# A change to a kernel

A Trainium2 kernel in Tile. Each change is traced through the code before it is run; then its result is given, and at the end why.

## The inputs

From the reference program:

~~~python
D_MODEL = 1024
BATCH = 1
SEQ = 512
DEPTH = 2
EPS = 1e-6
SSD_HEAD_DIM = 64
SSD_INNER = D_MODEL
SSD_HEADS = SSD_INNER // SSD_HEAD_DIM
SSD_GROUPS = 2
SSD_STATE = 128
SSD_CONV = 4
SSD_CHUNK = 128
SSD_XBC = SSD_INNER + 2 * SSD_GROUPS * SSD_STATE
MLA_HEADS = D_MODEL // 128
MLA_NOPE = 128
MLA_ROPE = 64
MLA_V = 128
MLA_Q_LORA = D_MODEL // 2
MLA_KV_LORA = D_MODEL // 4
MLA_QBLOCK = 128
ROPE_THETA = 10000.0
GDN_HEAD_K = 128
GDN_HEAD_V = 128
GDN_V_HEADS = D_MODEL // GDN_HEAD_V
GDN_QK_HEADS = GDN_V_HEADS // 2
GDN_CONV = 4
GDN_CHUNK = 64
GDN_QK = GDN_QK_HEADS * GDN_HEAD_K
GDN_VW = GDN_V_HEADS * GDN_HEAD_V
GDN_QKV = 2 * GDN_QK + GDN_VW
N_BRANCH = 3
D_FF = 4 * D_MODEL
IN_SIZES = (SSD_INNER, SSD_XBC, SSD_HEADS, MLA_Q_LORA, MLA_KV_LORA, MLA_ROPE,
            GDN_QKV, GDN_VW, GDN_V_HEADS, GDN_V_HEADS, N_BRANCH * D_MODEL)
kernel_name = 'hybrid_ssd_mla_gdn_parallel_block'
~~~

The reference program's inputs, by name, type and shape:

~~~text
x: float32 [1, 512, 1024]
positions: int32 [1, 512]
norm1_g: float32 [2, 1024]
w_in: float32 [2, 1024, 9568]
ssd_conv_w: float32 [2, 4, 1536]
ssd_conv_b: float32 [2, 1536]
ssd_dt_bias: float32 [2, 16]
ssd_a_log: float32 [2, 16]
ssd_d: float32 [2, 16]
ssd_norm_g: float32 [2, 1024]
mla_q_norm_g: float32 [2, 512]
mla_w_uq: float32 [2, 512, 1536]
mla_kv_norm_g: float32 [2, 256]
mla_w_ukv: float32 [2, 256, 2048]
gdn_conv_w: float32 [2, 4, 2048]
gdn_dt_bias: float32 [2, 8]
gdn_a_log: float32 [2, 8]
gdn_norm_g: float32 [2, 128]
w_ssd_out: float32 [2, 1024, 1024]
w_mla_out: float32 [2, 1024, 1024]
w_gdn_out: float32 [2, 1024, 1024]
w_out: float32 [2, 1024, 1024]
norm2_g: float32 [2, 1024]
w_up: float32 [2, 1024, 4096]
w_down: float32 [2, 4096, 1024]
final_norm_g: float32 [1024]
~~~

## The kernel

This version passes the check below. Parts that the changes do not touch are left out, as marked.

~~~python
import itertools
from contextlib import ExitStack, contextmanager
import numpy as np
import concourse.bass as bass
import concourse.tile as tile
from concourse import mybir
from concourse._compat import with_exitstack
F32 = mybir.dt.float32
F32R = mybir.dt.float32r
BF16 = mybir.dt.bfloat16
I32 = mybir.dt.int32
AF = mybir.ActivationFunctionType
ALU = mybir.AluOpType
AX = mybir.AxisListType
PSUM = bass.MemoryType.PSUM
DRAM = bass.MemoryType.DRAM
P = 128
S = 512
T = S // P
D = 1024
KD = D // P
EPS = 1e-6
O_SZ, O_XBC, O_DT, O_CQ, O_CKV, O_KR = 0, 1024, 2560, 2576, 3088, 3344
O_GQ, O_GK, O_GV, O_GZ, O_GB, O_GA, O_GATE = 3408, 3920, 4432, 5456, 6480, 6488, 6496
NBLK = 6
HALVES = (slice(0, S // 2), slice(S // 2, S))
PARAMS = ('gdn_conv_w', 'ssd_conv_w', 'ssd_conv_b', 'norm1_g', 'ssd_norm_g', 'mla_q_norm_g', 'mla_kv_norm_g',
          'gdn_norm_g', 'norm2_g')
ROWS = ('ssd_dt_bias', 'gdn_dt_bias', 'ssd_a_log', 'gdn_a_log', 'ssd_d')
# ... lines 30 to 44 left out
    inv = 10000.0 ** (-(np.arange(0, 64, 2).astype(np.float64)) / 64.0)
# ... lines 46 to 50 left out
def hybrid_kernel(ctx, tc, a, out, depth=2, taps=None):
# ... lines 52 to 54 left out
    def mk(pl, shape, dt, tag, bufs=None):
        return pl.tile(shape, dt, tag=tag, name=f"{tag}_{next(uid)}", bufs=bufs)
    def tap(name, ap):
        if taps and name in taps:
            sync.dma_start(taps[name], ap)
    def f32(ap):
        return ap.bitcast(F32)
    def bc_mid(ap, n):
        sh = list(ap.shape)
        return ap.unsqueeze(1).to_broadcast([sh[0], n] + sh[1:])
    def bc_last(ap, n):
        sh = list(ap.shape)
        return ap.unsqueeze(len(sh)).to_broadcast(sh + [n])
    cst = ctx.enter_context(tc.tile_pool(name="cst", bufs=1))
    sp = ctx.enter_context(tc.tile_pool(name="sp", bufs=1))
    wp = ctx.enter_context(tc.tile_pool(name="wp", bufs=4))
    lp = ctx.enter_context(tc.tile_pool(name="lp", bufs=1))
    ps_acc = ctx.enter_context(tc.tile_pool(name="ps_acc", bufs=4, space=PSUM))
    ps_sm = ctx.enter_context(tc.tile_pool(name="ps_sm", bufs=3, space=PSUM))
    dr = ctx.enter_context(tc.tile_pool(name="dr", bufs=1, space=DRAM))
    def acc_bank():
        return mk(ps_acc, [P, 512], F32, "acc")
    def y_bank():
        return mk(ps_sm, [P, 512], F32, "yt", 1)
    def sm_bank():
        return mk(ps_sm, [P, 512], F32, "sm")
    cm = a["cmats"]
    ct = mk(cst, [P, NBLK * P + 80], F32, "ct")
    def blk(i):
        return ct[:, i * P : (i + 1) * P]
# ... lines 85 to 95 left out
    def load_constants():
        sync.dma_start(ct[:, P : NBLK * P], cm[:, P : NBLK * P])
        sync.dma_start(inv_c, cm[:, (NBLK + 2) * P : (NBLK + 2) * P + 2])
        dve.tensor_copy(id_b, ident)
# ... lines 100 to 125 left out
    def split_half(raw, hold=None):
        n = raw.shape[1]
        hi, lo = hold or (mk(wp, [P, n], F32R, "whi"), mk(wp, [P, n], F32R, "wlo"))
        with tc.high_priority():
            act.copy(hi, raw)
            dve.tensor_tensor(lo, raw, f32(hi), ALU.subtract)
        return hi, lo
    def weights(w2d, c0, n, K, hold=None):
        kt = min(1024 // n, K // P)
        step = 512 // n
        for k0 in range(0, K // P, kt):
            raw = mk(wp, [P, kt * n], F32, "wraw", 2)
            sync.dma_start(raw.rearrange("p (k n) -> p k n", n=n),
                           w2d[k0 * P : (k0 + kt) * P, c0 : c0 + n].rearrange("(k p) n -> p k n", p=P))
            for q in range(0, kt, step):
                hi, lo = split_half(raw[:, q * n : (q + step) * n], hold and hold[k0 + q])
                v = lambda x: x.rearrange("p (k n) -> p k n", n=n)
                yield k0 + q, v(hi), v(lo)
    def mm3(o, ah, al, bh, bl, start, stop, more=False):
        pe.matmul(o, ah, bh, start=start, stop=False, skip_group_check=more)
        pe.matmul(o, ah, bl, start=False, stop=False, skip_group_check=more)
        pe.matmul(o, al, bh, start=False, stop=stop, skip_group_check=more)
    def dense_F(gen, cols, K, xh, xl, mid=None, banks=None):
        pss = banks or [acc_bank() for _ in cols]
        last = K // P - 1
        if mid:
            gen = list(gen)
            for i, hf in enumerate(HALVES):
                for ps, c in zip(pss, cols):
                    for k0, wh, wl in gen:
                        for k in range(wh.shape[1]):
                            kk = k0 + k
                            mm3(ps[:, hf], wh[:, k, c], wl[:, k, c], xh[kk][:, hf], xl[kk][:, hf], kk == 0, kk == last)
                if i == 0:
                    mid()
            return pss
        for k0, wh, wl in gen:
            for ps, c in zip(pss, cols):
                for k in range(wh.shape[1]):
                    a_, b_ = wh[:, k, c], wl[:, k, c]
                    mm3(ps[: a_.shape[1], :], a_, b_, xh[k0 + k], xl[k0 + k], k0 + k == 0, k0 + k == last)
        return pss
    def tiles(n):
        return [slice(i, i + P) for i in range(0, n, P)]
    def dense_T(gen, n, K, xh, xl, evac, cols=lambda w: w, mid=None, hook=None):
        pss = [acc_bank()[:, :n] for _ in range(T)]
        last = K // P - 1
        def part(w, ts):
            k0, wh, wl = w
            for t in ts:
                tok = slice(t * P, (t + 1) * P)
                for k in range(wh.shape[1]):
                    kk = k0 + k
                    mm3(pss[t], xh[kk][:, tok], xl[kk][:, tok], cols(wh[:, k, :]), cols(wl[:, k, :]), kk == 0, kk == last)
        if hook:
            gen = list(gen)
            for t in range(T):
                for w in gen:
                    part(w, (t,))
                evac(t, pss[t])
                hook(t)
            return
        if mid:
            lead = [next(gen) for _ in range(4)]
            for w in lead:
                part(w, (0, 1))
            mid()
            for w in lead:
                part(w, (2, 3))
        for w in gen:
            part(w, range(T))
        for t in range(T):
            evac(t, pss[t])
    def split_act(hi, lo, src):
        with tc.high_priority(30):
            act.copy(hi, src)
            dve.tensor_tensor(lo, src, f32(hi), ALU.subtract)
    def split_gain(hi, lo, ps, g):
        act.activation(hi, ps, AF.Copy, scale=g)
        dve.scalar_tensor_tensor(lo, ps, g, f32(hi), ALU.mult, ALU.subtract)
    def rsq(o, ss, scale, eps, exp=None):
        dve.tensor_scalar(o, ss, scale, eps, ALU.mult, ALU.add)
        pool.tensor_tensor(o, o, (exp if exp is not None else nhalf)[:, : o.shape[1]], ALU.pow)
    def silu2(o, x):
        act.activation(o, x, AF.Tanh, scale=0.5)
        dve.scalar_tensor_tensor(o, o, 1.0, x, ALU.add, ALU.mult)
    def hilo_tags(pl, base, n=KD, w=S):
        return ([mk(pl, [P, w], F32R, f"{base}h{k}") for k in range(n)],
                [mk(pl, [P, w], F32R, f"{base}l{k}") for k in range(n)])
    def square(o, x, pl, tag, bufs=2):
        jk = mk(pl, [P, 512], F32, tag, bufs)
        act.activation(jk, x, AF.Square, accum_out=o)
    def row_scale(ss):
        rs = mk(sp, [P, 1], F32, "nrs", 4)
        dve.tensor_tensor(rs, ss[:, 0:1], ss[:, 1:2], ALU.add)
        rsq(rs, rs, 1.0 / D, EPS)
        return rs
    def norm_half(i, xs, ssq, gcol, pl, hs, ls, tag="xr", bufs=4):
        xr = []
        for t in (2 * i, 2 * i + 1):
# ... lines 226 to 235 left out
    def load_params(ly):
        pc = mk(sp, [P, 155], F32, "pc", 2)
        prow = mk(sp, [P, 64], F32, "prow", 2)
        if ly == 0:
            act.dma_start(pc, a["pcols"][ly])
        else:
            sync.dma_start(pc, a["pcols"][ly])
            sync.dma_start(prow, a["prows"][ly].partition_broadcast(P))
        return pc, prow
    h_pool = ExitStack()
    hpl = h_pool.enter_context(tc.tile_pool(name="hp", bufs=1, reuse_waits="tile"))
# ... lines 247 to 249 left out
    def in_order(start):
        last = {}
        for i in nc.cur_bb.bb.instructions[start:]:
            if i.engine in last:
                tc.add_manual_dep(i, last[i.engine], mybir.DependencyInfo(mybir.DependencyClass.NoSync, mybir.DependencyReason.DATA),
                                  reason="in_order")
            last[i.engine] = i.name
        return [next(i for i in reversed(nc.cur_bb.bb.instructions) if i.engine == e.engine) for e in (act, dve)]
# ... lines 258 to 262 left out
    def spin(n):
        for i in range(n):
            pe.matmul(ps_warm, warm[:, :P], warm, start=True, stop=True)
# ... lines 266 to 273 left out
    def load_x(t):
        for i in range(2):
            hf = slice(i * 512, (i + 1) * 512)
            sync.dma_start(xt[:, t, hf], xsrc[t * P : (t + 1) * P, hf])
    def load_w(i):
        sync.dma_start(raws[i].rearrange("p (k n) -> p k n", n=512),
                       a["w_in"][0][2 * i * P : (2 * i + 2) * P, O_CQ : O_CQ + 512].rearrange("(k p) n -> p k n", p=P))
    def squares(t):
        for i in range(2):
            square(ssq[t][:, i : i + 1], xt[:, t, i * 512 : (i + 1) * 512], hpl, "hj")
        rs[t] = row_scale(ssq[t])
    def scale(t):
        xr[t] = mk(hpl, [P, D], F32, "xr", 4)
        dve.tensor_scalar(xr[t], xt[:, t], rs[t], None, ALU.mult)
    def split_w(*ks):
        for k in ks:
            hi, lo = split_half(raws[k // 2][:, k % 2 * 512 : k % 2 * 512 + 512], hold[k])
            first[k] = hi, lo
    def turn(g):
        banks = [sm_bank() for _ in range(3)] + [y_bank()]
        tok = HALVES[g]
        for b in range(4):
            for q in range(2):
                for j in range(2):
                    c = q * 256 + j * P
                    pe.transpose(banks[b][:, c : c + P], xr[2 * g + j][:, (b + 4 * q) * P : (b + 4 * q + 1) * P], ident)
        def put(*ks):
            for k in ks:
                split_gain(xh[k][:, tok], xl[k][:, tok], banks[k % 4][:, k // 4 * 256 : k // 4 * 256 + 256], params[0][:, 124 + k : 125 + k])
        piece[g] = put
    def products(ts, *ks):
        for k in ks:
            for t in ts:
                tok = slice(t * P, (t + 1) * P)
                mm3(cq_ps[t], xh[k][:, tok], xl[k][:, tok], *first[k], k == 0, k == KD - 1)
# ... lines 309 to 346 left out
    for ly in range(depth):
# ... lines 348 to 354 left out
        def behind():
            with ExitStack() as es:
                for i in ends if ly == 0 else ():
                    es.enter_context(tc.issue_after(i))
                yield
# ... lines 360 to 368 left out
            def second_half():
                norm_half(1, [xt[:, t] for t in range(T)], ssq, lambda k: col(g_n1 + k), xpl, xh, xl)
# ... lines 371 to 373 left out
        ml = mp.enter_context(tc.tile_pool(name="ml", bufs=1, reuse_waits="tile"))
# ... lines 375 to 423 left out
        def cum_rows(pl):
# ... lines 425 to 436 left out
            W = mk(pl, [P, T, P], F32R, "cw")
            M = mk(pl, [P, T, 4, P], F32R, "cm")
# ... lines 439 to 448 left out
        def seg_exp(pl, o, t, h0):
            w = mk(pl, [P, P], F32R, "sg", 2)
            dve.tensor_scalar(w, f32(cum[0][:, t]), sel[:, h0 // 4 : h0 // 4 + 1], None, ALU.mult)
            ps = sm_bank()
            pe.matmul(ps, w, cum[1][:, t].rearrange("p i l -> p (i l)"), start=True, stop=True)
            of = o.rearrange("p i l -> p (i l)")
            act.activation(of, ps, AF.Relu, scale=-1.0)
            act.activation(of, of, AF.Exp, scale=-1.0)
        mixed = [None] * KD
        def out_proj(w2d, br, yh, yl, pl, part=range(4)):
            for dp in part:
                tg = []
                for ps in dense_F(weights(w_in, O_GATE + br * D + dp * 256, 256, D), tiles(256), D, xh, xl):
                    t_ = mk(pl, [P, S], F32, "cva", 2)
                    act.activation(t_, ps, AF.Tanh, scale=0.5)
                    tg.append(t_)
                for j, ps in enumerate(dense_F(weights(w2d, dp * 256, 256, D), tiles(256), D, yh, yl)):
                    d = 2 * dp + j
                    if mixed[d] is None:
                        mixed[d] = mk(lp, [P, S], F32, "mix", 8)
                        dve.scalar_tensor_tensor(mixed[d], tg[j], 1.0, ps, ALU.add, ALU.mult)
                    else:
                        dve.scalar_tensor_tensor(tg[j], tg[j], 1.0, ps, ALU.add, ALU.mult)
                        dve.tensor_tensor(mixed[d], mixed[d], tg[j], ALU.add)
# ... lines 473 to 491 left out
        def ck_out(t, ps):
            act.copy(ck_tok[t], ps[:, :256])
            dve.tensor_copy(kr[:, t], bc_mid(ps[:, 256:320], 2))
            dve.tensor_copy(sv[:, t], ps[:, 320:352])
# ... lines 496 to 499 left out
        def rope(src):
            sw_ = mk(lp, [P, S], F32, "mix", 8)
            for i in range(4):
                act.dma_start(sw_[32 * i : 32 * i + 32], src[32 * (i ^ 1) : 32 * (i ^ 1) + 32])
            ta = mk(lp, [P, S], F32, "mix", 8)
            dve.tensor_tensor(ta, src, cosT, ALU.mult)
            dve.tensor_tensor(sw_, sw_, sinT, ALU.mult)
            dve.tensor_tensor(ta, ta, sw_, ALU.add)
            return ta
        kd = mk(lp, [P, S], F32, "mix", 8)
        ps = sm_bank()
        for t in range(T):
            pe.transpose(ps[:, t * P : (t + 1) * P], kr[:, t].rearrange("p i n -> p (i n)"), ident)
        act.copy(kd, ps)
        kpe = rope(kd)
        kph = mk(ml, [P, S], F32R, "kph")
        kps = mk(ml, [P, S], F32R, "kps")
        act.copy(kph, kpe)
        act.copy(kps[:64], kpe[:64])
        dve.tensor_tensor(kps[64:], kpe[64:], f32(kph[64:]), ALU.subtract)
        pts = [mk(ml, [P, S], F32R, f"pt{i}") for i in range(2)]
# ... lines 521 to 525 left out
        scale = (128 + 64) ** -0.5
        yh, yl = hilo_tags(lp, "y")
        for hp in range(4):
            def q_weights():
                for k0 in (0, 2):
# ... lines 531 to 533 left out
                    for k in range(2):
# ... lines 535 to 538 left out
                        pv = lambda x: x[:, 256:].rearrange("p (h n) -> p h n", h=2)
                        act.copy(nv(hi), rv[:, :, :P])
                        act.copy(pv(hi), rv[:, :, P:])
                        dve.tensor_tensor(nv(lo), rv[:, :, :P], f32(nv(hi)), ALU.subtract)
                        dve.tensor_tensor(pv(lo), rv[:, :, P:], f32(pv(hi)), ALU.subtract)
                        yield k0 + k, hi.unsqueeze(1), lo.unsqueeze(1)
            *pq, pp = dense_F(q_weights(), tiles(384), 512, cqh, cql)
            def head_tiles(pss, nm, c=None):
                res = []
                for ps in pss:
                    hi = mk(ml, [P, S], F32R, nm + "h", 3)
                    lo = mk(ml, [P, S], F32R, nm + "l", 3)
                    if c is None:
                        split_act(hi, lo, ps)
                    else:
                        act.mul(hi, ps, c)
                        dve.scalar_tensor_tensor(lo, ps, c, f32(hi), ALU.mult, ALU.subtract)
                    res.append((hi, lo))
                return res
            qs = head_tiles(pq, "q", scale)
            qp = mk(ml, [P, S], F32, "qp")
            act.mul(qp, pp, scale)
# ... lines 561 to 565 left out
            for j in range(2):
                half, other = (slice(64 * i, 64 * i + 64) for i in (j, 1 - j))
                act.copy(qps[j][half], qr[half])
                dve.tensor_tensor(qpl[j][half], qr[half], f32(qps[j][half]), ALU.subtract)
                act.copy(qps[j][other], qd[other])
            wkv = list(weights(a["mla_w_ukv"][ly], hp * 512, 512, 256))
            with tc.high_priority(30):
                ks = head_tiles(dense_F(wkv, [slice(0, P), slice(256, 256 + P)], 256, ckh, ckl), "k")
            vs = [[mk(ml, [P, T, P], F32R, nm, 2) for nm in ("vh", "vl")] for _ in range(2)]
            def ev(t, ps):
                for j in range(2):
                    split_act(*(x[:, t, :] for x in vs[j]), ps[:, j * P : (j + 1) * P])
            dense_T(wkv, 256, 256, ckh, ckl, ev, lambda w: w.rearrange("p (h n) -> p h n", h=2)[:, :, P:])
            for j in range(2):
                qh, ql = qs[j]
                kh, kl = ks[j]
                pn = []
                for t in range(T):
# ... lines 584 to 586 left out
                    o = ps[:, :n]
                    pe.matmul(o, qh[:, tok], kh[:, :n], start=True, stop=False)
                    pe.matmul(o, qh[:, tok], kl[:, :n], start=False, stop=False)
                    pe.matmul(o, ql[:, tok], kh[:, :n], start=False, stop=False)
                    pe.matmul(o, qps[j][:, tok], kps[:, :n], start=False, stop=False)
                    pe.matmul(o, qpl[j][:, tok], kph[:, :n], start=False, stop=False)
                    pe.matmul(ps[:, t * P : n], id_b, am_b[:, : n - t * P], start=False, stop=True)
                    n = (t + 1) * P
                    o = ps[:, :n]
                    mx = mk(sp, [P, 1], F32, "mx", 8)
                    dve.tensor_reduce(mx, o, AX.X, ALU.max, negate=True)
                    pt_ = mk(ml, [P, (t + 1) * P], F32, f"pn{t}", 2)
                    sm = mk(sp, [P, 1], F32, "sme", 8)
                    act.activation(pt_[:, :n], o, AF.Exp, bias=mx, accum_out=sm)
                    dve.reciprocal(sm, sm)
                    dve.tensor_scalar(pt_[:, :n], pt_[:, :n], sm, None, ALU.mult)
                    pn.append(pt_)
                po = y_bank()
                for kbs in ((0,), (1,), (3, 2)):
# ... lines 606 to 611 left out
                    if len(kbs) == 1:
# ... lines 613 to 615 left out
                        parts = [(kbs[0], kbs[0] * P, 0)]
                    else:
                        th, tl = pts
                        split_act(th[:, P:], tl[:, P:], ps[:, :n])
                        parts = [(2, 2 * P, 2 * P), (3, 2 * P, 0)]
                    for kb, c0, c in parts:
                        v_h, v_l = (x[:, kb, :] for x in vs[j])
                        o = po[:, c0:]
                        w = S - c0
                        pe.matmul(o, v_h, th[:, c : c + w], start=kb == 0, stop=False)
                        pe.matmul(o, v_h, tl[:, c : c + w], start=False, stop=False)
                        pe.matmul(o, v_l, th[:, c : c + w], start=False, stop=kb == T - 1)
                split_act(yh[2 * hp + j], yl[2 * hp + j], po)
                tap(f"oT{2 * hp + j}", f32(yh[2 * hp + j]))
            if hp == 0:
                dec, ndec, beta, dtq, dsk, g24 = step_sizes()
        mp.close()
        y_mla = (yh, yl)
        def conv_silu(pl, ps, taps_, bias, o):
            acc = mk(pl, [P, S], F32, "cva", 2)
            with tc.high_priority():
                if bias is None:
                    act.activation(acc, ps, AF.Copy, scale=taps_[3])
                else:
                    act.activation(acc, ps, AF.Identity, scale=taps_[3], bias=bias)
                for d in (1, 2, 3):
                    dve.scalar_tensor_tensor(acc[:, d:], ps[:, : S - d], taps_[3 - d], acc[:, d:], ALU.mult, ALU.add)
                silu2(o, acc)
        def silu_T(pl, c0, o):
            dense_T(weights(w_in, c0, 512, D), 512, D, xh, xl, lambda t, ps: silu2(o[:, t, :], ps))
        bp = ExitStack()
        br = bp.enter_context(tc.tile_pool(name="br", bufs=1, reuse_waits="tile"))
        def ssd_group(g, yh, yl):
            h0 = 8 * g
            xs = mk(br, [P, T, 512], F32, "tok", 5)
            z = mk(br, [P, T, 512], F32, "tok", 5)
            bt = mk(br, [P, S], F32, "ft", 6)
            ctl = mk(br, [P, S], F32, "ft", 6)
            btok = mk(br, [P, T, P], F32, "kt", 2)
            def conv(ps, c, o):
                conv_silu(br, ps, [sconv(j, c) for j in range(4)], col(sconv_b + c), o)
            for which, c in ((bt, 8 + g), (ctl, 10 + g)):
                (ps,) = dense_F(weights(w_in, O_XBC + c * P, P, D), tiles(P), D, xh, xl)
                conv(ps, c, which)
            ps = sm_bank()
            for t in range(T):
                pe.transpose(ps[:, t * P : (t + 1) * P], bt[:, t * P : (t + 1) * P], ident)
            act.activation(btok.rearrange("p t n -> p (t n)"), ps, AF.Copy, scale=0.25)
            for cp in range(2):
                for j, pj in enumerate(dense_F(weights(w_in, O_XBC + 512 * g + 256 * cp, 256, D), tiles(256), D, xh, xl)):
                    xf = mk(br, [P, S], F32, "ft4", 2)
                    conv(pj, 4 * g + 2 * cp + j, xf)
                    ps = sm_bank()
                    for t in range(T):
                        pe.transpose(ps[:, t * P : (t + 1) * P], xf[:, t * P : (t + 1) * P], ident)
                    act.copy(xs[:, :, (2 * cp + j) * P : (2 * cp + j + 1) * P], ps.rearrange("p (t n) -> p t n", t=T))
            silu_T(br, O_SZ + 512 * g, z)
            hv8 = lambda x: x.rearrange("p (h n) -> p h n", h=8)
            ss = mk(sp, [P, T], F32, "sss")
            st = None
            for t in range(T):
                tok = slice(t * P, (t + 1) * P)
                e2 = [mk(br, [P, 4, P], F32, "eE", 2) for _ in range(2)]
                for q in range(2):
                    seg_exp(br, e2[q], t, h0 + 4 * q)
                ps = sm_bank()
                pe.matmul(ps[:, :P], bt[:, tok], ctl[:, tok], start=True, stop=True)
                cb = mk(br, [P, P], F32, "gk", 2)
                dve.scalar_tensor_tensor(cb, ps[:, :P], 0.25, incl, ALU.mult, ALU.mult)
                for e in e2:
                    dve.tensor_tensor(e, e, bc_mid(cb, 4), ALU.mult)
                xd = mk(br, [P, 512], F32, "wk0")
                dve.tensor_tensor(hv8(xd), hv8(xs[:, t, :]), bc_last(dtq[:, t, h0 : h0 + 8], 64), ALU.mult)
                py = sm_bank()
                for h in range(8):
                    pe.matmul(py[:, h * 64 : (h + 1) * 64], e2[h // 4][:, h % 4, :], xd[:, h * 64 : (h + 1) * 64], start=True, stop=True)
                y = mk(br, [P, 512], F32, "wk1")
                dve.tensor_tensor(hv8(y), hv8(xs[:, t, :]), bc_last(dsk[:, h0 : h0 + 8], 64), ALU.mult)
                dve.tensor_tensor(y, y, py, ALU.add)
                if t > 0:
                    po = sm_bank()
                    pe.matmul(po, ctl[:, tok], st, start=True, stop=True)
                    y2 = mk(br, [P, 512], F32, "wk2")
                    dve.tensor_tensor(hv8(y2), hv8(po), bc_last(dec[:, 0, t, h0 : h0 + 8], 64), ALU.mult)
                    dve.tensor_tensor(y, y, y2, ALU.add)
                if t < T - 1:
                    xe = mk(br, [P, 512], F32, "wk3")
                    dve.tensor_tensor(hv8(xe), hv8(xd), bc_last(dec[:, 1, t, h0 : h0 + 8], 64), ALU.mult)
                    pst = sm_bank()
                    pe.matmul(pst, btok[:, t, :], xe, start=True, stop=True)
                    sn = mk(br, [P, 512], F32, "st", 2)
                    if t == 0:
                        act.copy(sn, pst)
                    else:
                        dve.tensor_tensor(hv8(sn), hv8(st), bc_last(dec[:, 2, t, h0 : h0 + 8], 64), ALU.mult)
                        dve.tensor_tensor(sn, sn, pst, ALU.add)
# ... lines 712 to 719 left out
            for c in range(4):
                k = 4 * g + c
                ps = y_bank()
                for t in range(T):
                    pe.transpose(ps[:, t * P : (t + 1) * P], z[:, t, c * P : (c + 1) * P], ident)
                split_gain(yh[k], yl[k], ps, col(g_ssd + k))
                tap(f"yssd{k}", f32(yh[k]))
        hv = lambda x: x.rearrange("p (h n) -> p h n", h=4)
        prs = lambda x: x.rearrange("p (i j) n -> p i j n", i=2)
        bc_j = lambda x: x.unsqueeze(2).to_broadcast([P, 2, 2, P])
        def gconv_silu(ps, c, o):
            conv_silu(br, ps, [gconv(j, c) for j in range(4)], None, o)
        def key_tiles(c0):
            res = [mk(br, [P, S], F32, "ft", 6) for _ in range(2)]
            for i, ps in enumerate(dense_F(weights(w_in, O_GQ + c0 * P, 256, D), tiles(256), D, xh, xl)):
                gconv_silu(ps, c0 + i, res[i])
            return res
        def gdn_matrix(u):
# ... lines 738 to 741 left out
            for t in range(T):
                tok = slice(t * P, (t + 1) * P)
                pg = sm_bank()
                for i in range(2):
                    pe.matmul(pg[:, i * P : (i + 1) * P], kT[i][:, tok], kT[i][:, tok], start=True, stop=True)
                gk = mk(br, [P, 2, P], F32, f"wk{t}")
                for i in range(2):
                    dve.scalar_tensor_tensor(gk[:, i], hv(pg)[:, i], 1.0, ident, ALU.mult, ALU.mult, accum_out=ssq[:, i, t : t + 1])
                dve.tensor_tensor(gk, hv(pg)[:, 0:2], bc_mid(nstrict, 2), ALU.mult)
                gks.append(gk)
            dve.tensor_scalar(ssq, ssq, 4.0 * EPS, None, ALU.add)
            ork = mk(sp, [P, 2, T], F32, "gork", 2)
# ... lines 754 to 762 left out
            for t in range(T):
                e = mk(br, [P, 4, P], F32, "eE", 2)
                seg_exp(br, e, t, hd0)
                sync.dma_start(d_e[u, t], e.rearrange("p i l -> p (i l)"))
# ... lines 767 to 775 left out
            return kT, ork, cc, cd, nt
        def gdn_blocks(nts):
            nb, xb = (mk(br, [P, 32, 32], F32, n) for n in ("bA", "bB"))
            sync.dma_start(nb, d_n.rearrange("u h b i j -> (u h b) i j"))
            xf = xb.rearrange("p i j -> p (i j)")
            pool.memset(xf, 0.0)
            pool.memset(xf[:, ::33], 1.0)
            for m in range(31):
                pd = mk(br, [P, 31 - m, m + 1], F32, "gQ", 2)
                dve.tensor_tensor(pd, bc_last(nb[:, m, m + 1 :], m + 1), bc_mid(xb[:, m, : m + 1], 31 - m), ALU.mult)
                dve.tensor_tensor(xb[:, m + 1 :, : m + 1], xb[:, m + 1 :, : m + 1], pd, ALU.add)
            xbt = nb
            dve.tensor_copy(xbt, xb.rearrange("p i j -> p j i"))
            sync.dma_start(d_x.rearrange("u h b i j -> (u h b) i j"), xb)
            sync.dma_start(d_y.rearrange("u h b i j -> (u h b) i j"), xbt)
            xs = [mk(br, [P, 16, 64], F32, n) for n in ("bA", "bB")]
            for u in range(2):
                pool.memset(xs[u][:32, :, 32:], 0.0)
                for b, c in ((0, 0), (1, 32), (2, 0)):
                    sync.dma_start(xs[u][32 * b : 32 * b + 32, :, c : c + 32], d_x[u][:, b].rearrange("h i j -> i h j"))
                ntf = nts[u].rearrange("p t h n -> p (t h) n")
                for b in range(4):
                    sl = slice(32 * b, 32 * b + 32)
                    sync.dma_start(ntf[sl, :, sl], d_y[u][:, b].rearrange("h i j -> i h j"))
            return xs
        def gdn_inverses(nts, xs):
            N = [nt.rearrange("p t h n -> p (t h) n") for nt in nts]
            EV = [slice(64 * p_, 64 * p_ + 32) for p_ in range(2)]
            OD = [slice(64 * p_ + 32, 64 * p_ + 64) for p_ in range(2)]
            v32 = lambda x: x.rearrange("p (h n) -> p h n", n=32)
            v64 = lambda x: x.rearrange("p (h n) -> p h n", n=64)
            qs, hs = [], [[], []]
            for u in range(2):
                ps = sm_bank()
                q = mk(br, [P, 512], F32, "eE", 2)
                for ev_, od in zip(EV, OD):
                    for i in range(16):
                        pe.matmul(ps[od, i * 32 : (i + 1) * 32], N[u][ev_, i, od], xs[u][ev_, i, :32], start=True, stop=True)
                act.copy(q[OD[0]], ps[OD[0]])
                dve.tensor_copy(q[OD[1]], ps[OD[1]])
                qs.append(q)
            for u in range(2):
                ps = sm_bank()
                q = qs[u]
                for p_, (ev_, od) in enumerate(zip(EV, OD)):
                    for i in range(16):
                        c = slice(i * 32, (i + 1) * 32)
                        pe.matmul(ps[ev_, c], q[od, c], N[u][od, i, od], start=True, stop=True)
                        if p_ == 0:
                            pe.matmul(ps[od, c], N[u][od, i, od], q[od, c], start=True, stop=True)
                dve.tensor_copy(xs[u][OD[0], :, :32], v32(ps[OD[0]]))
                for ev_, od in zip(EV, OD):
                    act.copy(N[u][ev_, :, od], v32(ps[ev_]))
            for u in range(2):
                for i0 in (0, 8):
                    ps = sm_bank()
                    q = mk(br, [P, 512], F32, "eE", 2)
                    for i in range(8):
                        pe.matmul(ps[64:, i * 64 : (i + 1) * 64], N[u][:64, i0 + i, 64:], xs[u][:64, i0 + i, :], start=True, stop=True)
                    (dve.tensor_copy if i0 else act.copy)(q[64:], ps[64:])
                    ps = sm_bank()
                    for i in range(8):
                        pe.matmul(ps[:64, i * 64 : (i + 1) * 64], q[64:, i * 64 : (i + 1) * 64], N[u][64:, i0 + i, 64:], start=True, stop=True)
                    act.copy(N[u][:64, i0 : i0 + 8, 64:], v64(ps[:64]))
        def gdn_unit(u, kT, ork, cc, cd, Yt, yh, yl):
            hd0 = 16 + 4 * u
            qT = key_tiles(2 * u)
            pss = sm_bank()
            for i in range(2):
                sq = mk(br, [P, S], F32, "ft4", 2)
                act.activation(sq, qT[i], AF.Square)
                for t in range(T):
                    pe.matmul(pss[:, i * T + t : i * T + t + 1], sq[:, t * P : (t + 1) * P], ones[:, 0:1], start=True, stop=True)
            ssq = mk(sp, [P, 2, T], F32, "gss", 2)
            dve.tensor_scalar(ssq.rearrange("p i t -> p (i t)"), pss[:, :8], 4.0 * EPS, None, ALU.add)
            rq = mk(sp, [P, 2, T], F32, "grq", 2)
            pool.tensor_tensor(rq.rearrange("p i t -> p (i t)"), ssq.rearrange("p i t -> p (i t)"), nhalf[:, :8], ALU.pow)
            ktok = [mk(br, [P, T, P], F32, "kt", 2) for i in range(2)]
            for i in range(2):
                ps = sm_bank()
                for t in range(T):
                    pe.transpose(ps[:, t * P : (t + 1) * P], kT[i][:, t * P : (t + 1) * P], ident)
                act.copy(ktok[i].rearrange("p t n -> p (t n)"), ps)
            v = mk(br, [P, T, 512], F32, "tok", 5)
            gz = mk(br, [P, T, 512], F32, "tok", 5)
            for i in range(2):
                for j, pj in enumerate(dense_F(weights(w_in, O_GV + (4 * u + 2 * i) * P, 256, D), tiles(256), D, xh, xl)):
                    h = 2 * i + j
# ... lines 864 to 874 left out
            for t in range(T):
                tok = slice(t * P, (t + 1) * P)
                Y = Yt[:, t]
                e = mk(br, [P, 4, P], F32, "eE", 2)
                sync.dma_start(e.rearrange("p i l -> p (i l)"), d_e[u, t])
                pg = sm_bank()
                for i in range(2):
                    pe.matmul(pg[:, i * P : (i + 1) * P], kT[i][:, tok], qT[i][:, tok], start=True, stop=True)
                gk = mk(br, [P, 2, P], F32, "gk", 2)
                dve.tensor_tensor(gk, hv(pg)[:, 0:2], bc_mid(incl, 2), ALU.mult)
# ... lines 885 to 887 left out
                if t > 0:
                    pk = sm_bank()
                    for i in range(2):
                        pe.matmul(pk[:, i * 256 : (i + 1) * 256], kT[i][:, tok], st[:, i * 256 : (i + 1) * 256], start=True, stop=True)
                    for h in range(4):
                        dve.scalar_tensor_tensor(hv(r)[:, h], hv(pk)[:, h], ndec[:, t, 4 * u + h : 4 * u + h + 1], hv(r)[:, h], ALU.mult, ALU.add)
                pw = sm_bank()
                prev = None
                for h in (3, 2, 1, 0):
                    m = pe.matmul(pw[:, h * P : (h + 1) * P], Y[:, h, :], r[:, h * P : (h + 1) * P], start=True, stop=True)
                    if prev is not None:
                        tc.add_manual_dep(m.ins, prev, mybir.DependencyInfo(mybir.DependencyClass.NoSync, mybir.DependencyReason.DATA),
# ... lines 900 to 904 left out
                if t < T - 1:
# ... lines 906 to 909 left out
                    for i in range(2):
                        pe.matmul(pS[:, i * 256 : (i + 1) * 256], ktok[i][:, t, :], vd[:, i * 256 : (i + 1) * 256], start=True, stop=True)
                    sn = mk(br, [P, 512], F32, "st", 2)
                    if t == 0:
                        act.copy(sn, pS)
                    else:
                        for h in range(4):
                            dve.scalar_tensor_tensor(hv(sn)[:, h], hv(st)[:, h], hdec(2, t, h), hv(pS)[:, h], ALU.mult, ALU.add)
                po = sm_bank()
                for h in range(4):
                    pe.matmul(po[:, h * P : (h + 1) * P], pt_[:, h, :], vn[:, h * P : (h + 1) * P], start=True, stop=True)
                o = mk(br, [P, 512], F32, "wk3")
                if t > 0:
                    pq = sm_bank()
                    for i in range(2):
                        pe.matmul(pq[:, i * 256 : (i + 1) * 256], qT[i][:, tok], st[:, i * 256 : (i + 1) * 256], start=True, stop=True)
                    act.copy(o, po)
                    for h in range(4):
                        dve.scalar_tensor_tensor(hv(o)[:, h], hv(pq)[:, h], hdec(0, t, h), hv(o)[:, h], ALU.mult, ALU.add)
                else:
                    act.copy(o, po)
                st = sn
                for h in range(4):
# ... lines 933 to 935 left out
                for j in range(2):
                    dve.tensor_scalar(rqt.rearrange("p (i j) -> p i j", j=2)[:, :, j], rq[:, :, t], 128.0 ** -0.5, None, ALU.mult)
                ms = mk(sp, [P, 4], F32, "gms", 2)
                dve.tensor_tensor(ms, ss[:, t, :], rqt, ALU.mult)
                dve.tensor_tensor(ms, ms, rqt, ALU.mult)
                rsq(ms, ms, 1.0 / 128, EPS)
                dve.scalar_tensor_tensor(ms, ms, 0.5, rqt, ALU.mult, ALU.mult)
                for h in range(4):
                    gzh = hv(gz[:, t, :])[:, h]
                    dve.scalar_tensor_tensor(gzh, gzh, ms[:, h : h + 1], hv(o)[:, h], ALU.mult, ALU.mult)
            for c in range(4):
                k = 4 * u + c
                ps = y_bank()
                for t in range(T):
                    pe.transpose(ps[:, t * P : (t + 1) * P], gz[:, t, c * P : (c + 1) * P], ident)
                split_gain(yh[k], yl[k], ps, col(g_gdn))
                tap(f"ygdn{k}", f32(yh[k]))
        cum[:] = cum_rows(br)
        d_n, d_x, d_y = (mk(dr, [2, 16, 4, 32, 32], F32, n, 2) for n in ("d_n", "d_x", "d_y"))
        d_e = mk(dr, [2, T, P, 512], F32, "d_e", 2)
        mats = [gdn_matrix(u) for u in range(2)]
        nts = [m[4] for m in mats]
        blocks = gdn_blocks(nts)
        ys = hilo_tags(lp, "y")
        ssd_group(0, *ys)
        gdn_inverses(nts, blocks)
        out_proj(a["w_mla_out"][ly], 1, *y_mla, br, (0, 1))
        ssd_group(1, *ys)
        out_proj(a["w_mla_out"][ly], 1, *y_mla, br, (2, 3))
        out_proj(a["w_ssd_out"][ly], 0, *ys, br)
        yg = hilo_tags(lp, "y")
        for u in range(2):
            gdn_unit(u, *mats[u], *yg)
        out_proj(a["w_gdn_out"][ly], 2, *yg, br)
        bp.close()
        h_pool = ExitStack()
        hpl = h_pool.enter_context(tc.tile_pool(name="hp", bufs=1, reuse_waits="tile"))
        h = mk(hpl, [P, T, D], F32, "h")
        for t in range(T):
            sync.dma_start(h[:, t, :], xsrc[t * P : (t + 1) * P, :])
        mh, mlo = hilo_tags(lp, "y")
        for d in range(KD):
            split_act(mh[d], mlo[d], mixed[d])
        last = ly == depth - 1
        hts = [h[:, t] for t in range(T)]
        ssq = [mk(sp, [P, 2], F32, "nss", 4) for _ in range(T)]
        xh, xl = hilo_tags(lp, "x")
        n2 = lambda i, pl, *tag: norm_half(i, hts, ssq, lambda k: col(g_n2 + k), pl, xh, xl, *tag)
        with tc.tile_pool(name="wo", bufs=1, reuse_waits="tile") as wo:
            for c in range(2):
                def ev(t, ps):
                    hs_ = h[:, t, c * 512 : (c + 1) * 512]
                    dve.scalar_tensor_tensor(hs_, ps, 0.5, hs_, ALU.mult, ALU.add)
                    square(ssq[t][:, c : c + 1], hs_, wo, "hj")
                hold = list(zip(*hilo_tags(wo, "w"))) if c == 1 else None
                hook = (lambda t: t == 2 and n2(0, wo, "xr", 2)) if c == 1 else None
                dense_T(weights(a["w_out"][ly], c * 512, 512, D, hold), 512, D, mh, mlo, ev, hook=hook)
        h_ssq = [mk(sp, [P, 2], F32, "nss", 4) for _ in range(T)]
# ... lines 994 to 996 left out
        def finish(t):
            sync.dma_start(hd[t * P : (t + 1) * P, :], h[:, t, :])
        with tc.tile_pool(name="ff", bufs=1, reuse_waits="tile") as fp:
            fk = lambda x: x.rearrange("p (k n) -> p k n", k=2)
            def up(qd, after):
                (yh, yl), mx = hilo_tags(lp, "y"), [mk(lp, [P, S], F32R, "mix", 8) for _ in range(8)]
                fx = [mk(fp, [P, S], F32R, f"fx{i}") for i in range(4)]
                ops = {}
                for i, n in enumerate(("a11", "a12", "a22", "s1")):
                    ops[n] = [(yh[2 * i + e], yl[2 * i + e]) for e in range(2)]
                ops["s2"], ops["s3"] = ([(mx[4 * i + 2 * e], mx[4 * i + 2 * e + 1]) for e in range(2)] for i in range(2))
                ops["s4"] = [(fx[2 * e], fx[2 * e + 1]) for e in range(2)]
                def put(n, e, src):
                    split_act(*(fk(x) for x in ops[n][e]), src)
                def comb(n, e, x, y, op):
                    s = fk(mk(fp, [P, S], F32, "fs", 3))
                    dve.tensor_tensor(s, x, y, op)
                    put(n, e, s)
                    return s
                fs = []
                for c in range(4):
                    f = mk(fp, [P, 2 * S], F32, "f", 4)
                    mid = (lambda: n2(1, fp, "f", 4)) if qd == c == 0 else None
                    banks = None
                    if qd > 0 and c < 2:
                        banks = [sm_bank(), sm_bank() if c else y_bank()]
                    for j, ps in enumerate(dense_F(weights(a["w_up"][ly], qd * 1024 + c * 256, 256, D), tiles(256), D, xh, xl, mid, banks)):
                        act.activation(f[:, j * S : (j + 1) * S], ps, AF.Relu)
                    act.activation(f, f, AF.Square)
                    t0, t1 = (fk(f)[:, :, hf] for hf in HALVES)
                    fs.append((t0, t1))
                    if c < 2:
                        put("a11", c, t0)
                        comb("s3", c, t0, t1, ALU.subtract)
                    else:
                        e = c - 2
                        put("a12", e, t0)
                        s = comb("s1", e, fs[e][1], t1, ALU.subtract)
                        s = comb("s2", e, s, fs[e][0], ALU.subtract)
                        def rest(e=e, t0=t0, t1=t1, s=s):
                            comb("s4", e, t0, s, ALU.add)
                            put("a22", e, t1)
# ... lines 1039 to 1044 left out
                def plus(o, x, y):
                    for q in (slice(0, 1024), slice(1024, 2048)):
                        dve.tensor_tensor(o[:, q], x[:, q], y[:, q], ALU.add)
                def after(c):
                    i, j = ((0, 0), (0, 1), (1, 1), (1, 0))[c]
                    b[i, j] = mk(fp, [P, 4 * 512], F32, f"wr{i}{j}")
                    rows, cols = (slice(o + 512 * e, o + 512 * (e + 1)) for o, e in ((qd * D, i), (0, j)))
                    sync.dma_start(b[i, j].rearrange("p (k n) -> p k n", k=4), a["w_down"][ly][rows, cols].rearrange("(k p) n -> p k n", p=P))
                    if c == 2:
                        b["p1"] = mk(fp, [P, 4 * 512], F32, "wp1")
                        plus(b["p1"], b[0, 0], b[0, 1])
                    if c == 3:
                        plus(b[0, 1], b[0, 1], b[1, 1])
                return b, after
            def down(qd, ops, b, rest):
                x, z = ([acc_bank() for _ in range(2)] for _ in range(2))
                def product(ps, n, raw, start, i, j, op, done):
                    w = []
                    for k in range(4):
                        w.append(split_half(raw(k)))
                        if done == 2 and qd == 3:
                            continue
# ... lines 1067 to 1079 left out
                def mul(ps, n, w, k, t, start):
                    ah, al = (o[:, k % 2 * 256 + t * P : k % 2 * 256 + (t + 1) * P] for o in ops[n][k // 2])
                    mm3(ps[t], ah, al, *w[k], start and k == 0, k == 3, not start)
# ... lines 1083 to 1092 left out
                of = lambda o: lambda k: o[:, k * 512 : (k + 1) * 512]
                product(x, "a11", of(b11), True, 0, 0, ALU.add, 0)
                rest()
                product(z, "s1", of(p1), True, 1, 1, ALU.add, 0)
                p4 = b11
                for q, o in enumerate(halves):
# ... lines 1099 to 1113 left out
            def last_product(ps, op, raw, gb):
                NS = mybir.DependencyInfo(mybir.DependencyClass.NoSync, mybir.DependencyReason.DATA)
# ... lines 1116 to 1120 left out
                def store(r, c, eng=sync):
                    eng.dma_start(out[0][rows(r), c], hr(r, c))
                def add_square(t, c, ss):
                    hs_, n = hr(2 + t, c), c.stop - c.start
                    dve.tensor_tensor(hs_, hs_, ps[t][:, c], ALU.add)
                    jk = mk(fp, [P, S], F32, "fs", 3)
                    if n == 256:
                        dve.scalar_tensor_tensor(jk[:, :n], hs_, 1.0, hs_, ALU.mult, ALU.mult, accum_out=ss)
                    else:
                        act.activation(jk[:, :n], hs_, AF.Square, accum_out=ss)
# ... lines 1131 to 1136 left out
                A, B = slice(0, 256), slice(256, 512)
# ... lines 1138 to 1166 left out
                for i in nc.cur_bb.bb.instructions[start:]:
                    if i.engine in prev:
                        tc.add_manual_dep(i, prev[i.engine], NS, reason="in_order")
# ... lines 1170 to 1176 left out
        if not last:
            xpl = h_pool.enter_context(tc.tile_pool(name="xp", bufs=1, reuse_waits="tile"))
# ... lines 1179 to 1181 left out
_INS = ['x', 'positions', 'w_in', 'mla_w_uq', 'mla_w_ukv', 'w_ssd_out', 'w_mla_out', 'w_gdn_out', 'w_out', 'w_up',
        'w_down', 'final_norm_g']
def lay_out(inputs):
    v = {n: np.asarray(x) for n, x in inputs.items()}
    res = {n: np.ascontiguousarray(v[n]) for n in _INS}
    depth = v["w_in"].shape[0]
    cols = np.concatenate([v[n].reshape(depth, -1, P) for n in PARAMS], axis=1)
    res["pcols"] = np.ascontiguousarray(cols.transpose(0, 2, 1))
    res["prows"] = np.concatenate([v[n] for n in ROWS], axis=1)
    res["w_ck"] = np.concatenate([v["w_in"][:, :, c : c + n] for c, n in ((O_CKV, 256), (O_KR, 64), (O_DT, 16), (O_GA, 8), (O_GB, 8))], axis=2)
    res["cmats"] = shape_constants()
    return res
def kernel(**inputs):
# ... lines 1195 to 1198 left out
    for name, v in lay_out(inputs).items():
        arrays[f"in_{name}_dram"] = v
        args[name] = nc.dram_tensor(f"in_{name}_dram", v.shape, mybir.dt.from_np(v.dtype), kind="ExternalInput").ap()
    out = nc.dram_tensor("out_0_dram", (1, S, D), F32, kind="ExternalOutput").ap()
# ... lines 1203 to 1207 left out
~~~

## The check

Each version is built for the chip and then run in the instruction-level simulator with its race detector on. The run must end, and the outputs must be finite and agree with the reference within bounds. A version can fail by a data race, a semaphore race, a deadlock, NaN or inf, wrong values, a read of memory that it has not written, or a refusal by the build. The simulator fills memory that was never written with NaN and refuses most reads of bytes that still belong to an earlier tile. Tile gives a tile its slot at its first write; tiles of one tag take their slots in the order in which the code first writes them, while other ready work may be reordered; a deadlock over slots is found when the kernel is built.

## Change 1, to the kernel above

~~~diff
--- before.py
+++ after.py
@@ -645,7 +645,7 @@
             dense_T(weights(w_in, c0, 512, D), 512, D, xh, xl, lambda t, ps: silu2(o[:, t, :], ps))
         bp = ExitStack()
         br = bp.enter_context(tc.tile_pool(name="br", bufs=1, reuse_waits="tile"))
-        def ssd_group(g, yh, yl):
+        def ssd_group(g, yh, yl, between):
             h0 = 8 * g
             xs = mk(br, [P, T, 512], F32, "tok", 5)
             z = mk(br, [P, T, 512], F32, "tok", 5)
@@ -657,6 +657,7 @@
             for which, c in ((bt, 8 + g), (ctl, 10 + g)):
                 (ps,) = dense_F(weights(w_in, O_XBC + c * P, P, D), tiles(P), D, xh, xl)
                 conv(ps, c, which)
+                next(between, None)
             ps = sm_bank()
             for t in range(T):
                 pe.transpose(ps[:, t * P : (t + 1) * P], bt[:, t * P : (t + 1) * P], ident)
@@ -669,6 +670,7 @@
                     for t in range(T):
                         pe.transpose(ps[:, t * P : (t + 1) * P], xf[:, t * P : (t + 1) * P], ident)
                     act.copy(xs[:, :, (2 * cp + j) * P : (2 * cp + j + 1) * P], ps.rearrange("p (t n) -> p t n", t=T))
+                    next(between, None)
             silu_T(br, O_SZ + 512 * g, z)
             hv8 = lambda x: x.rearrange("p (h n) -> p h n", h=8)
             ss = mk(sp, [P, T], F32, "sss")
@@ -804,8 +806,8 @@
             OD = [slice(64 * p_ + 32, 64 * p_ + 64) for p_ in range(2)]
             v32 = lambda x: x.rearrange("p (h n) -> p h n", n=32)
             v64 = lambda x: x.rearrange("p (h n) -> p h n", n=64)
-            qs, hs = [], [[], []]
-            for u in range(2):
+            held = []
+            def seed(u):
                 ps = sm_bank()
                 q = mk(br, [P, 512], F32, "eE", 2)
                 for ev_, od in zip(EV, OD):
@@ -813,10 +815,10 @@
                         pe.matmul(ps[od, i * 32 : (i + 1) * 32], N[u][ev_, i, od], xs[u][ev_, i, :32], start=True, stop=True)
                 act.copy(q[OD[0]], ps[OD[0]])
                 dve.tensor_copy(q[OD[1]], ps[OD[1]])
-                qs.append(q)
-            for u in range(2):
+                held.append(q)
+            def pairs(u):
                 ps = sm_bank()
-                q = qs[u]
+                q = held.pop(0)
                 for p_, (ev_, od) in enumerate(zip(EV, OD)):
                     for i in range(16):
                         c = slice(i * 32, (i + 1) * 32)
@@ -826,17 +828,28 @@
                 dve.tensor_copy(xs[u][OD[0], :, :32], v32(ps[OD[0]]))
                 for ev_, od in zip(EV, OD):
                     act.copy(N[u][ev_, :, od], v32(ps[ev_]))
+            def left(u, i0):
+                ps = sm_bank()
+                q = mk(br, [P, 512], F32, "eE", 2)
+                for i in range(8):
+                    pe.matmul(ps[64:, i * 64 : (i + 1) * 64], N[u][:64, i0 + i, 64:], xs[u][:64, i0 + i, :], start=True, stop=True)
+                (dve.tensor_copy if i0 else act.copy)(q[64:], ps[64:])
+                held.append(q)
+            def right(u, i0):
+                ps = sm_bank()
+                q = held.pop(0)
+                for i in range(8):
+                    pe.matmul(ps[:64, i * 64 : (i + 1) * 64], q[64:, i * 64 : (i + 1) * 64], N[u][64:, i0 + i, 64:], start=True, stop=True)
+                act.copy(N[u][:64, i0 : i0 + 8, 64:], v64(ps[:64]))
+            for step in (seed, pairs):
+                for u in range(2):
+                    step(u)
+                yield
             for u in range(2):
-                for i0 in (0, 8):
-                    ps = sm_bank()
-                    q = mk(br, [P, 512], F32, "eE", 2)
-                    for i in range(8):
-                        pe.matmul(ps[64:, i * 64 : (i + 1) * 64], N[u][:64, i0 + i, 64:], xs[u][:64, i0 + i, :], start=True, stop=True)
-                    (dve.tensor_copy if i0 else act.copy)(q[64:], ps[64:])
-                    ps = sm_bank()
-                    for i in range(8):
-                        pe.matmul(ps[:64, i * 64 : (i + 1) * 64], q[64:, i * 64 : (i + 1) * 64], N[u][64:, i0 + i, 64:], start=True, stop=True)
-                    act.copy(N[u][:64, i0 : i0 + 8, 64:], v64(ps[:64]))
+                for step in (left, right):
+                    for i0 in (0, 8):
+                        step(u, i0)
+                    yield
         def gdn_unit(u, kT, ork, cc, cd, Yt, yh, yl):
             hd0 = 16 + 4 * u
             qT = key_tiles(2 * u)
@@ -957,10 +970,13 @@
         nts = [m[4] for m in mats]
         blocks = gdn_blocks(nts)
         ys = hilo_tags(lp, "y")
-        ssd_group(0, *ys)
-        gdn_inverses(nts, blocks)
+        ssd_group(0, *ys, iter(()))
+        inv = gdn_inverses(nts, blocks)
+        next(inv)
         out_proj(a["w_mla_out"][ly], 1, *y_mla, br, (0, 1))
-        ssd_group(1, *ys)
+        ssd_group(1, *ys, inv)
+        for _ in inv:
+            pass
         out_proj(a["w_mla_out"][ly], 1, *y_mla, br, (2, 3))
         out_proj(a["w_ssd_out"][ly], 0, *ys, br)
         yg = hilo_tags(lp, "y")
~~~

### Trace

1. Hunks, in order.
 - `ssd_group` gains a parameter `between`.
 - After each of the two `conv(ps, c, which)` calls it runs `next(between, None)`.
 - After each `act.copy(xs[...], ...)` it runs the same, four times per call.
 - In `gdn_inverses`, `qs`/`hs` become `held`; the first loop body becomes `seed(u)`: one `sm` bank, one `eE` tile.
 - The second loop body becomes `pairs(u)`: one `sm` bank, `held.pop(0)`, writes to `xs[u]` and `N[u]`.
 - The third body is cut into `left(u, i0)` (one `sm` bank, one `eE` tile) and `right(u, i0)` (one `sm` bank, writes `N[u]`). The function becomes a generator.
 - The call sites: `iter(())` for group 0, `inv` advanced once before `out_proj`, passed to group 1, then drained.

2. Does every step run, and before its consumer? The yields come after both seeds (1), both pairs (2), left u=0 (3), right u=0 (4), left u=1 (5), right u=1 (6). The first `next(inv)` emits seeds 0 and 1. Group 1 calls `next` 2 + 2·2 = 6 times: pairs; left(0,0), left(0,8); right(0,0), right(0,8); left(1,·); right(1,·); the sixth ends the generator, and the default `None` absorbs that. `for _ in inv: pass` then finds nothing. The readers, `Y = Yt[:, t]` in `gdn_unit`, are traced after group 1, `out_proj` and `yg`. All matrix writes thus precede them in trace order, and Tile derives the waits from accesses. Group 0 passes an empty iterator, whose `next(..., None)` returns `None`. Both call sites of `ssd_group` have the new argument.

3. Does `held` hand the right tile to each reader? Trips: seed(0) appends q0, seed(1) appends q1; pairs(0) pops q0, pairs(1) pops q1; list empty. left(0,0) appends a, left(0,8) appends b; right(0,0) pops a, right(0,8) pops b. For u=1 the same with c, d. The queue is first-in, first-out, and each pop matches its `u` and `i0`. `u`, `i0`, `ps` and `q` are parameters or locals of each function, so suspending the generator does not rebind them.

4. Can the two `eE` slots deadlock? Before the seeds, group 0 takes `e2` pairs, each released after its `py` products. q0 and q1 then fill both slots, and stay through `out_proj(..., (0, 1))`, which allocates only `cva`, `mix` and the weight tiles, and through group 1's first convolution, which uses `ft`, `cva` and the `acc` bank. Nothing there asks for `eE`. pairs(0) and pairs(1) are the last readers of q0 and q1. Next writers: left(0,0) takes q0's slot, left(0,8) q1's. Their readers right(0,0) and right(0,8) are written before left(1,0) asks for a slot. After right(1,8) both slots go to `e2` in group 1's scan, which begins after `silu_T`, later than the sixth `next`. At most two `eE` tiles are live at once, and each new request waits only on earlier instructions. This cycle suspicion closes on `e2 = [... "eE", 2 ...]` standing after the last step.

5. The `sm` tag has three slots. Does a bank stay open across a yield? In seed the bank is copied to q by ACT and DVE inside the step. In pairs it is copied to `xs` and `N`. In left and right, one copy drains it. None is kept in `held`. Group 1's own `ps` at the insertion points: after `conv` it is an `acc` bank already read; after `act.copy(xs...)` the transposing `sm` bank has had its last read. left(0,0), left(0,8), right(0,0) can use banks 0, 1, 2, and right(0,8) returns to bank 0 once left(0,0)'s copy ends. No wait points forward. The second `pj` of `dense_F` remains in an `acc` bank during a step, of which there are four; the step needs none.

6. Does splitting left from right alter values? Old order for one u: left(0), right(0), left(8), right(8). New: left(0), left(8), right(0), right(8). left(u,8) reads `N[u][:64, 8..15, 64:]` and `xs[u][:64, 8..15, :]`. right(u,0) writes `N[u][:64, 0..7, 64:]`; the index ranges are disjoint. right reads `N[u][64:, ...]`, which neither left nor right writes. So the moved left(·,8) sees the same bytes as before. For u=1 the tiles are separate from u=0's.

7. Do the bytes survive for longer? `xs[u]` sits in tags `bA`, `bB` with one slot each. Printed requests for these tags are only in `gdn_blocks`, twice, both before the seeds. In `ssd_group` the name `xs` is a different local from tag `tok`, so the generator's own argument is not shadowed. The `N[u]` tiles come from `gdn_matrix`, partly left out, so their tag is unseen; but `gdn_unit(u, *mats[u], ...)` reads them after both groups, so their lifetime already covers group 1 and is not lengthened. `held` tiles come from `br`, which closes only at `bp.close()`, after the drain.

8. Are all read bytes written? pairs reads `q[od]` for partitions 32–63 and 96–127: written by `act.copy(q[OD[0]], ...)` and `dve.tensor_copy(q[OD[1]], ...)`. left reads `xs[u][:64]`: partitions 0–31 columns 0–31 by DMA, columns 32–63 by the memset; partitions 32–63 columns 32–63 by DMA, columns 0–31 by pairs. pairs is emitted one `next` before left(0), two ahead of everything for u=1. right reads `q[64:]`, written in full by left: 8·64 = 512 columns. No unwritten byte is reached.

9. Bank collisions and accumulate bits. The Trainium skill's PSUM page warns that TensorE writes from different row tiles into one bank and quadrant collide. In pairs, `ps[ev_]` and `ps[od]` for the first pair both come from rows 32–63, in quadrants 0 and 1; the second pair writes quadrant 2 from rows 96–127. In seed, quadrant 1 comes from rows 0–31 and quadrant 3 from rows 64–95. No quadrant has two row tiles. Each matmul has `start=True, stop=True`, so clearing bits elsewhere harms no open sum; and no step shares a bank with an accumulating group, since those are in `acc`. Reads from the bank by ACT and DVE are ordered by Tile after the matmuls.

10. New neighbours on engines. Around a step on PE stand `dense_F` groups into `acc` banks and transposes into another `sm` slot. A group is not cut open: `dense_F` has returned before each `next`. On DVE the inserted operations are single-input copies from PSUM, so the two-input quadrant hang of the Trainium skill's VectorE page has no candidate among them. `conv_silu`'s high-priority block closes before `next`, so the steps take no raised priority from it.

11. Names. `inv` is assigned in `hybrid_kernel`; the printed `inv = 10000.0 ** ...` lies in the host-side constants, while the kernel uses `inv_c`. `rope_tables` is partly left out, but the printed lines show no kernel reader of `inv`. `qs` and `hs` have no remaining use in the generator. No tag, shape or slot count grows, so space is unchanged.

12. Weighing: the riskiest new access is pairs reading q0 and q1 after `out_proj` and a convolution have been placed between; it closes because no `eE` request lies between `seed` and `pairs`. The moved left(u,8) closes on disjoint `i0` ranges. No fault was found; the forecast is that the version passes.

Verdict before the run: it passes the check (chance of passing: 93 in 100).

### Result

The version passed the check.

## Why change 1 passed

A near version deadlocked:

~~~text
DeadlockException: Deadlock detected!
Tile wk0_1018_4469 (needed by I-4470, InstTensorTensor from kernel.py::690) is waiting for a slot of tag 'wk0' of pool 'br' (bufs=1); all of that tag's slots are held by wk0_1003_4426.
Tile wk1_1020_4480 (needed by I-4481, InstTensorTensor from kernel.py::695) is waiting for a slot of tag 'wk1' of pool 'br' (bufs=1); all of that tag's slots are held by wk1_1005_4437.
Tile eE_995_4406 (needed by I-4412, InstActivation from kernel.py::455) is waiting for a slot of tag 'eE' of pool 'br' (bufs=2); all of that tag's slots are held by eE_966_4235, eE_967_4236.
[cut]
~~~

From that version to this one (the hunks that bear on the fault; 2 others are left out):

~~~diff
--- before.py
+++ after.py
@@ -671,5 +671,5 @@
                         pe.transpose(ps[:, t * P : (t + 1) * P], xf[:, t * P : (t + 1) * P], ident)
                     act.copy(xs[:, :, (2 * cp + j) * P : (2 * cp + j + 1) * P], ps.rearrange("p (t n) -> p t n", t=T))
-                next(between, None)
+                    next(between, None)
             silu_T(br, O_SZ + 512 * g, z)
             hv8 = lambda x: x.rearrange("p (h n) -> p h n", h=8)
@@ -830,18 +829,26 @@
                 for ev_, od in zip(EV, OD):
                     act.copy(N[u][ev_, :, od], v32(ps[ev_]))
+            def left(u, i0):
+                ps = sm_bank()
+                q = mk(br, [P, 512], F32, "eE", 2)
+                for i in range(8):
+                    pe.matmul(ps[64:, i * 64 : (i + 1) * 64], N[u][:64, i0 + i, 64:], xs[u][:64, i0 + i, :], start=True, stop=True)
+                (dve.tensor_copy if i0 else act.copy)(q[64:], ps[64:])
+                held.append(q)
+            def right(u, i0):
+                ps = sm_bank()
+                q = held.pop(0)
+                for i in range(8):
+                    pe.matmul(ps[:64, i * 64 : (i + 1) * 64], q[64:, i * 64 : (i + 1) * 64], N[u][64:, i0 + i, 64:], start=True, stop=True)
+                act.copy(N[u][:64, i0 : i0 + 8, 64:], v64(ps[:64]))
+            for step in (seed, pairs):
+                for u in range(2):
+                    step(u)
+                yield
             for u in range(2):
-                yield
-                qs = [mk(br, [P, 512], F32, "eE", 2) for _ in range(2)]
-                for i0, q in zip((0, 8), qs):
-                    ps = sm_bank()
-                    for i in range(8):
-                        pe.matmul(ps[64:, i * 64 : (i + 1) * 64], N[u][:64, i0 + i, 64:], xs[u][:64, i0 + i, :], start=True, stop=True)
-                    (dve.tensor_copy if i0 else act.copy)(q[64:], ps[64:])
-                yield
-                for i0, q in zip((0, 8), qs):
-                    ps = sm_bank()
-                    for i in range(8):
-                        pe.matmul(ps[:64, i * 64 : (i + 1) * 64], q[64:, i * 64 : (i + 1) * 64], N[u][64:, i0 + i, 64:], start=True, stop=True)
-                    act.copy(N[u][:64, i0 : i0 + 8, 64:], v64(ps[:64]))
+                for step in (left, right):
+                    for i0 in (0, 8):
+                        step(u, i0)
+                    yield
         def gdn_unit(u, kT, ork, cc, cd, Yt, yh, yl):
             hd0 = 16 + 4 * u
~~~

The easiest place to break was the two-slot `eE` tag: the last `right` steps must be written before group 1's scan asks for `e2`. `next(between, None)` stands inside the `j` loop, so group 1 calls it 2 + 4 = 6 times. After the seeds, five calls suffice: pairs, left and right for unit 0, left and right for unit 1. The sixth only ends the generator.

The near version had that line one level out: 2 + 2 = 4 calls. The fourth wrote unit 1's left half, leaving two `eE` tiles whose readers came only in `for _ in inv`, after the scan. The message shows this: `eE_995_4406`, needed by an InstActivation, likely in `seg_exp`, waits while `eE_966_4235` and `eE_967_4236` hold both slots. Their consecutive numbers fit `qs = [mk(...) for _ in range(2)]`; that they are unit 1's left tiles is likely, since the message names no writer. The late right products likely could not run ahead, because their `sm` banks come after the scan's in write order. The `wk0` and `wk1` waits likely follow from the stalled scan.

The rule, from the check's statement and the message: a tag's tiles take slots in written order, so a holder's last reader must not depend on a later request that needs its slot. Moving only that line into the near version: not run.

The trace in hindsight. Steps 2 and 4 decided it: six calls, with both `eE` slots free before the scan.

Step 4, "allocates only `cva`, `mix` and the weight tiles": `out_proj` also takes `acc` banks through `dense_F`; no `eE` request is added.

Step 5, "left(0,0), left(0,8), right(0,0) can use banks 0, 1, 2": two `sm` tiles, for `btok` and the first `xs` transpose, come between left and right, so right(0,0) is the fifth request, not the third.

Step 8, "two ahead of everything for u=1": pairs is call 1 and left(1) call 4, three ahead.

Step 9, "since those are in `acc`": this holds for the groups traced around the steps, but not for the whole kernel, where `po = y_bank()` and the `sm_bank()` banks in `up` accumulate too.

Step 11, "`rope_tables` is partly left out": no printed line names it, and the absence of a printed reader of `inv` does not rest on it.

Step 7 notes left-out `gdn_matrix` lines but rests on the printed later reader. The pass settles the slot and lifetime doubts; the bank-collision question on a chip is not run.

To carry over. When work is cut into a generator and resumed inside another routine, count the resumptions against the yields and check that the last reader of every held slot is written before that routine makes a request of the same tag that needs that slot.
